# A change to a kernel

A Trainium2 kernel in raw Bass. Each change is traced through the code before it is run; then its result is given, and at the end why.

## The inputs

From the reference program:

~~~python
D_MODEL = 1024
BATCH = 1
SEQ = 256
DEPTH = 2
CHUNK = 64
D_MIX = D_MODEL
D_POOL = D_MIX // 2
POOL_WINDOWS = (2, 4, 8, 16)
N_POOL_GROUPS = len(POOL_WINDOWS)
POOL_GROUP = D_POOL // N_POOL_GROUPS
D_MLSTM = D_MIX - D_POOL
N_MLSTM_HEADS = 4
MLSTM_HEAD_DIM = D_MLSTM // N_MLSTM_HEADS
CONV_WIDTH = 4
D_IN = D_POOL + 4 * D_MLSTM + 2 * N_MLSTM_HEADS
D_FF_DENSE = ((8 * D_MODEL // 3 + 127) // 128) * 128
N_EXPERTS = 8
TOP_K = 2
D_FF_EXPERT = 7 * D_MODEL // 2
N_DENSE_LAYERS = (DEPTH + 1) // 2
N_MOE_LAYERS = DEPTH // 2
ALPHA = (2 * DEPTH) ** 0.25
BETA = (8 * DEPTH) ** -0.25
LN_EPS = 1e-5
kernel_name = "hybrid_pool_mlstm_moe_deepnorm"
_drawn_inputs = setup_inputs
def setup_inputs(seed: int = 0) -> dict:
    key = jax.random.key(seed)
    ks = jax.random.split(key, 24)
    f32 = jnp.float32
    H = N_MLSTM_HEADS
    nrm = lambda k, shape, scale: jax.random.normal(k, shape, f32) * scale
    x = nrm(ks[0], (BATCH, SEQ, D_MODEL), 1.0)
    w_in = nrm(ks[1], (DEPTH, D_MODEL, D_IN), D_MODEL ** -0.5)
    gate_bias0 = jnp.concatenate([jnp.zeros((H,), f32), jnp.linspace(3.0, 6.0, H, dtype=f32)])
    b_gates = gate_bias0[None, :] + nrm(ks[2], (DEPTH, 2 * H), 0.1)
    conv_w = nrm(ks[3], (DEPTH, CONV_WIDTH, 2 * D_MLSTM), CONV_WIDTH ** -0.5)
    conv_b = nrm(ks[4], (DEPTH, 2 * D_MLSTM), 0.02)
    pool_w = nrm(ks[5], (DEPTH, N_POOL_GROUPS, POOL_GROUP, POOL_GROUP), POOL_GROUP ** -0.5)
    pool_scale = 1.0 + nrm(ks[6], (DEPTH, D_POOL), 0.1)
    mlstm_g = 1.0 + nrm(ks[7], (DEPTH, D_MLSTM), 0.1)
    w_out = nrm(ks[8], (DEPTH, D_MIX, D_MODEL), BETA * D_MIX ** -0.5)
    ln1_g = 1.0 + nrm(ks[9], (DEPTH, D_MODEL), 0.05)
    ln1_b = nrm(ks[10], (DEPTH, D_MODEL), 0.02)
    ln2_g = 1.0 + nrm(ks[11], (DEPTH, D_MODEL), 0.05)
    ln2_b = nrm(ks[12], (DEPTH, D_MODEL), 0.02)
    wg_dense = nrm(ks[13], (N_DENSE_LAYERS, D_MODEL, D_FF_DENSE), D_MODEL ** -0.5)
    wu_dense = nrm(ks[14], (N_DENSE_LAYERS, D_MODEL, D_FF_DENSE), D_MODEL ** -0.5)
    wd_dense = nrm(ks[15], (N_DENSE_LAYERS, D_FF_DENSE, D_MODEL), BETA * D_FF_DENSE ** -0.5)
    w_router = nrm(ks[16], (N_MOE_LAYERS, D_MODEL, N_EXPERTS), D_MODEL ** -0.5)
    b_router = nrm(ks[17], (N_MOE_LAYERS, N_EXPERTS), 0.01)
    wg_exp = nrm(ks[18], (N_MOE_LAYERS, N_EXPERTS, D_MODEL, D_FF_EXPERT), D_MODEL ** -0.5)
    wu_exp = nrm(ks[19], (N_MOE_LAYERS, N_EXPERTS, D_MODEL, D_FF_EXPERT), D_MODEL ** -0.5)
    wd_exp = nrm(ks[20], (N_MOE_LAYERS, N_EXPERTS, D_FF_EXPERT, D_MODEL), BETA * D_FF_EXPERT ** -0.5)
    return {"x": x, "w_in": w_in, "b_gates": b_gates, "conv_w": conv_w, "conv_b": conv_b,
            "pool_w": pool_w, "pool_scale": pool_scale, "mlstm_g": mlstm_g, "w_out": w_out,
            "ln1_g": ln1_g, "ln1_b": ln1_b, "ln2_g": ln2_g, "ln2_b": ln2_b,
            "wg_dense": wg_dense, "wu_dense": wu_dense, "wd_dense": wd_dense,
            "w_router": w_router, "b_router": b_router,
            "wg_exp": wg_exp, "wu_exp": wu_exp, "wd_exp": wd_exp}
def setup_inputs(seed=0):
    import zlib
    import numpy as np
    out = dict(_drawn_inputs(seed))
    spreads = {}
    factors = {'conv_b': 8.0, 'b_router': 18.616}
    for name, (base, spread) in spreads.items():
        noise = np.random.default_rng([zlib.crc32(name.encode()), seed]).standard_normal(out[name].shape)
        drawn = base * np.exp(spread * noise) if base else spread * noise
        out[name] = __import__('jax').numpy.asarray(drawn.astype(out[name].dtype))
    for name, factor in factors.items():
        out[name] = (out[name] * factor).astype(out[name].dtype)
    return out
~~~

## The kernel

This version passes the check below. Parts that the changes do not touch are left out, as marked.

~~~python
from contextlib import ExitStack
import numpy as np
import concourse.bass as bass
from concourse import mybir
F32 = mybir.dt.float32
F32R = mybir.dt.float32r
I32 = mybir.dt.int32
ALU = mybir.AluOpType
ACT = mybir.ActivationFunctionType
AX_X = mybir.AxisListType.X
P = 128
T = 256
TT = T // P
D = 1024
DK = D // P
HALF = 512
LAYERS = 2
HEADS = 4
DH = 128
GROUPS = 4
TAPS = 4
PAD = TAPS - 1
D_POOL = 512
D_MLSTM = 512
GATE_COL = D_POOL + 4 * D_MLSTM
F_DENSE = 2816
F_EXP = 3584
E = 8
TOP_K = 2
FBLK = 512
DENSE_BLOCKS = -(-F_DENSE // FBLK)
BLOCK_COLS = (2048, 1536)
EXP_BLOCKS = len(BLOCK_COLS)
QUARTER = tuple(w // 4 for w in BLOCK_COLS)
Q_CHUNKS = tuple(w // P for w in QUARTER)
B_CHUNKS = tuple(4 * n for n in Q_CHUNKS)
assert sum(BLOCK_COLS) == F_EXP
ALPHA = (2 * LAYERS) ** 0.25
# ... lines 39 to 47 stand in the diff
PAIRS = E // 2
CAP_A = ITEM_CAP[0::2]
BANKS_A = [c // SIDE for c in CAP_A]
UNIT = 2048
RAW = 7
HIGH = 4
SPLIT = 3
HI_AHEAD = HIGH - 1
AHEAD = SPLIT - 1
MIXER_KINDS = [(k, h) for k in "vqkpo" for h in range(2)] + [("w", h) for h in range(4)]
MIXER_UNITS = len(MIXER_KINDS)
DENSE_CHUNKS = F_DENSE // P
DENSE_LAST = DENSE_CHUNKS - 4 * (DENSE_BLOCKS - 1)
assert DENSE_LAST == 2
EUNIT = 4096
PER_UNIT = 2
DOWN_PER = EUNIT // D
GATE_UNITS = DK // PER_UNIT
DOWN_UNITS = tuple(n // DOWN_PER for n in B_CHUNKS)
ITEM_UNITS = EXP_BLOCKS * 2 * GATE_UNITS + sum(DOWN_UNITS)
def block_order(blocks):
    out = []
    for b in range(blocks):
        out += [("g", b), ("u", b)]
        if b:
            out.append(("d", b - 1))
    return out + [("d", blocks - 1)]
DENSE_ORDER = [(k, b, h) for k, b in block_order(DENSE_BLOCKS) for h in range(2 if b < DENSE_BLOCKS - 1 else 1)]
def block_phases(p, b):
    g, d = range(GATE_UNITS), range(DOWN_UNITS[b])
    if (p, b) == (PAIRS - 1, EXP_BLOCKS - 1):
        return [("A", "g", g), ("B", "g", g[:1]), ("A", "u", g), ("B", "g", g[1:]), ("A", "d", d), ("B", "u", g), ("B", "d", d)]
    return [("A", "g", g), ("B", "g", g), ("A", "u", g), ("B", "u", g), ("A", "d", d), ("B", "d", d)]
UNITS = [(p, b, stream, kind, q) for p in range(PAIRS) for b in range(EXP_BLOCKS)
         for stream, kind, qs in block_phases(p, b) for q in qs]
N_UNITS = len(UNITS)
AT = {u: n for n, u in enumerate(UNITS)}
EXTRA = [(kind, b, q) for b in range(EXP_BLOCKS) for kind in "gud"
         for q in range(DOWN_UNITS[b] if kind == "d" else GATE_UNITS)]
assert N_UNITS == 2 * PAIRS * ITEM_UNITS and len(EXTRA) == ITEM_UNITS
def turned_a_after(p, b):
    return ("B", "g", 2) if (p, b) == (PAIRS - 1, EXP_BLOCKS - 1) else ("B", "u", 0)
def turned_b_after(p, b):
    return ("B", "u", GATE_UNITS - 1) if (p, b) == (PAIRS - 1, EXP_BLOCKS - 1) else ("A", "d", 0)
# ... lines 92 to 119 left out
SPLIT_PAIR = CAP_A.index(FULL)
# ... lines 121 to 126 left out
    slot, use, before, times = {}, {}, {}, [0] * RING
# ... lines 128 to 146 left out
C_IOTA = C_ONES + T
# ... lines 148 to 155 left out
R_LN = {(1, "g"): 0, (1, "b"): 16, (2, "g"): 32, (2, "b"): 48}
R_CONVB, R_POOLS, R_MG, R_CONVW = 64, 80, 88, 96
class Steps:
    def __init__(self, eng, sem, base=0):
        self.eng, self.sem, self.base, self.n = eng, sem, base, 0
    def add(self, ins):
        ins.then_inc(self.sem, 1)
# ... lines 163 to 165 left out
    def then(self, ins):
        self.add(ins)
        self.wait()
def build(nc, x_rows, x_cols, front, wgu_0, wgu_1, wd_exp, gates_d, pool_d, ln_d, par_d, consts, out):
    with ExitStack() as ctx:
# ... lines 171 to 174 left out
        with ExitStack() as front_only:
# ... lines 176 to 182 left out
            parts = ahead_sb("parts", [P, 5 * D])
# ... lines 184 to 186 left out
        ring_end = sb("ring_end", [P, D])
        assert (RAW + SPLIT + HIGH + 2) * UNIT + 5 * D == RING * EUNIT + D
        tokens = sb("tokens", [P, TT, D])
        work = sb("work", [P, TT, D])
        y_q = sb("y_q", [P, 3, D // 4])
# ... lines 192 to 211 left out
        at = [0]
# ... lines 213 to 240 left out
        ln_old, ln_new = (shaped(arena[:, n:n + 2 * D], [2, D]) for n in (at[0] - 2 * D, 2048))
        ln_last = shaped(ring[LN_SLOT][:, 0:2 * D], [2, D])
        ln_mid = shaped(arena[:, ARENA - 2 * D:ARENA], [2, D])
        ln_rows = {1: ln_old, 2: ln_mid, 3: ln_new}
        rows = carve([4, T])
        u_raw = rows
        qkT = carve([8, T])
        yT = qkT
        r_i, r_f, r_l, r_m = (rows[0:HEADS, n, :] for n in range(4))
# ... lines 250 to 261 left out
        def picks_of(cap):
            return shaped(ring_end[:, 0:TT * (cap + NARROW)], [TT, cap + NARROW])
        pick_x = shaped(ring_end[:, 0:TT * P], [TT, P])
        scat = shaped(ring_end[:, D - 2 * T:], [2, T])
        assert TT * (FULL + NARROW) + 2 * T <= D
# ... lines 267 to 269 left out
        y_a = carve([D])
        esg_n = carve([2, HALF])
        eh_n = carve([B_CHUNKS[0], NARROW])
        xg_n = carve([DK, NARROW])
# ... lines 274 to 277 left out
        def slots_of(p):
            return slots_in[p == SPLIT_PAIR]
# ... lines 280 to 307 left out
        same = on_side([E, E])
# ... lines 309 to 324 left out
        psum = ctx.enter_context(nc.psum_tensor("bank", [P, 8, HALF], F32))
        bank = [psum[:, n, :] for n in range(8)]
# ... lines 327 to 330 left out
        iota = cst[:, C_IOTA:C_IOTA + P]
# ... lines 332 to 351 left out
        warm_ready, xf_dve, xlo_ready, absf_ready, rows_ready, conv_ready, v_ready, cols_ready, arg_ready, w_ready, \
            ypool_ready, vones_ready, hvar_ready, h_ready, ym_ready, ylo_ready, var_ready, xhat_ready, dh_ready, \
            dlo_ready, logit_ready, chosen_ready, eh_ready, xgfirst_ready, xglo_ready, elo_ready, part_done, ya_placed, \
            acc_done, out_ready, steps, count_ready, pick_a, pick_b, pickc_ready, cur_ready, order_ready, table_ready = map(sem, (
# ... lines 356 to 359 left out
                "out_ready", "steps", "count_ready", "pick_a", "pick_b", "pickc_ready", "cur_ready",
# ... lines 361 to 387 left out
        Y_PARTS = [(slice(None), slice(0, 2)), (slice(None), slice(2, 4))] + \
                  [(slice(None), slice(GROUPS, 8), slice(t * P, (t + 1) * P)) for t in range(TT)]
# ... lines 390 to 401 left out
        WORK_A, GATE_B, UP_B = 0, 4, 6
        EXTRA_TURNS = EXP_BLOCKS * FULL // SIDE
# ... lines 404 to 465 left out
        def turns_extra(j, b, n):
            return j * EXTRA_TURNS + (MAIN_TURNS + FULL // SIDE * b + n)
# ... lines 468 to 471 left out
        def _(sp):
# ... lines 473 to 479 left out
            for n in range(4):
                c = slice(n * FBLK, (n + 1) * FBLK)
# ... lines 482 to 509 left out
            for n in LOADS:
                p, b, stream, kind, q = UNITS[n]
                if (p, stream) not in experts:
# ... lines 513 to 515 left out
                    experts[p, stream] = order_at(slice(at_e, at_e + 1))
# ... lines 517 to 536 left out
            for q in range(4):
                t, n = divmod(q, 2)
                c = slice(n * HALF, (n + 1) * HALF)
# ... lines 540 to 543 left out
        def _(pool):
# ... lines 545 to 576 left out
            def convs(l):
                pool.wait_ge(absf_ready, l + 1)
                for n, c in enumerate(POOL_CONVS):
# ... lines 580 to 584 left out
                    for j in range(1, TAPS):
                        st.then(g.tensor_scalar(prod_pool, zqk[:, c, j:j + T], par_col(("conv_w", j), l, c), None,
                                                ALU.mult))
                        ins = g.tensor_tensor(acc, acc, prod_pool, ALU.add)
                        if j < TAPS - 1:
                            st.then(ins)
                        else:
                            ins.then_inc(convp_ready, 1)
# ... lines 593 to 619 left out
        def _(act):
# ... lines 621 to 632 left out
            def round_first(n):
                act.wait_ge(first_in[n], 16)
                c = slice(n * FBLK, (n + 1) * FBLK)
# ... lines 636 to 658 left out
            def mixer(l):
# ... lines 660 to 664 left out
                for t in range(TT):
                    rows = slice(64 * t, 64 * t + HEADS)
                    ins = a.activation(r_i[:, t * P:(t + 1) * P], bank[6][rows, 0:P], ACT.Identity, bias=gate_b[rows, l:l + 1])
                ins.then_inc(gate_i, 1)
# ... lines 669 to 813 left out
            def take_first():
                act.wait_ge(first_mm, 1)
                a.copy(gathered_of(CAP_A[0])[:, 0:4, :].rearrange("p k c -> p (k c)"),
                       bank[FIRST_BANKS[0]][:, 0:4 * CAP_A[0]]).then_inc(xg_ready, 1)
# ... lines 818 to 820 left out
            def take_both(p, q):
                cap = CAP_A[p]
                act.wait_ge(gather_a, gathered(p, q)[0])
                ks = slice(2 * q, 2 * q + 2)
                both = bank[GATHER_BANK][:, 0:2 * (cap + NARROW)].rearrange("p (k c) -> p k c", k=2)
# ... lines 826 to 829 left out
            def hidden_side(p, b, n):
                at_e = hidden_of(CAP_A[p], b).rearrange("p (j c) t -> p c j t", j=4)[:, :, :, n * SIDE:(n + 1) * SIDE]
                a.copy(at_e, bank[WORK_A + n][:, 0:QUARTER[b]].rearrange("p (c j t) -> p c j t", j=4, t=SIDE)) \
                    .then_inc(eha_ready, 1)
            def hidden_full(b, n):
                at_e = hidden_of(FULL, b)[:, n * Q_CHUNKS[b]:(n + 1) * Q_CHUNKS[b], :]
# ... lines 836 to 858 left out
            def hidden_narrow(i, b):
                act.wait_ge(eturn_b, i + 1)
                for n in range(2):
                    at_e = eh_n[:, 0:B_CHUNKS[b], :].rearrange("p (h m c) t -> p m c h t", h=2, m=2)[:, n]
                    ins = a.copy(at_e, bank[GATE_B + n][:, 0:QUARTER[b]].rearrange("p (c h t) -> p c h t", h=2, t=NARROW))
                ins.then_inc(ehn_ready, 1)
            def experts():
                for n, (p, b, stream, kind, q) in enumerate(UNITS):
                    i, step = EXP_BLOCKS * p + b, (stream, kind, q)
                    last = p == PAIRS - 1
# ... lines 869 to 885 left out
                    if b == 0 and step == ("A", "d", DOWN_UNITS[b] - 1):
                        act.wait_ge(unit_done, done(n))
                        if CAP_A[p] == FULL:
                            a.copy(shaped(y_a, [2, HALF]), banks_of(SUM_A, 2, HALF)).then_inc(ysa_first, 1)
                        else:
                            a.copy(y_q[:, 0:BANKS_A[p], :], banks_of(SUM_A, BANKS_A[p], D // 4)).then_inc(ysa_first, 1)
# ... lines 892 to 901 left out
            def extra(j):
                act.wait_ge(gather_a, j + (4 * (PAIRS - 1) + 1))
                a.copy(shaped(xg, [2, HALF]), banks_of(FIRST_BANKS[0], 2, HALF)).then_inc(xg_ready, 1)
                for u, (kind, b, q) in enumerate(EXTRA):
                    if kind == "g" and q == GATE_UNITS - 1:
                        act.wait_ge(unit_done, done_extra(j, u))
                        act.wait_ge(eturn_a, turns_extra(j, b, 0))
                        if b == 0:
                            act.wait_ge(scat_mm, 4 * j + 4 * (PAIRS - 1))
# ... lines 911 to 918 left out
                act.wait_ge(st_mm, j + (PAIRS + 1))
# ... lines 920 to 933 left out
        def _(dve):
# ... lines 935 to 950 left out
            def subtract_first(n):
                dve.wait_ge(hi_first, n + 1)
                c = slice(n * FBLK, (n + 1) * FBLK)
# ... lines 954 to 965 left out
            def x_low_half(s, t, n):
                dve.wait_ge(xhi_ready, x_half(s, t, n))
                at_x = (slice(None), slice(4 * n, 4 * n + 4), slice(t * P, (t + 1) * P))
# ... lines 969 to 973 left out
            def mixer(l):
# ... lines 975 to 989 left out
                for t in range(TT):
                    rows = slice(64 * t + 32, 64 * t + 32 + HEADS)
                    st.add(v.tensor_scalar(r_f[:, t * P:(t + 1) * P], bank[6][rows, 0:P], gate_b[rows, l:l + 1], None, ALU.add))
# ... lines 993 to 1009 left out
                def conv(c):
# ... lines 1011 to 1016 left out
                    for j in range(1, TAPS):
                        ins = v.scalar_tensor_tensor(out=acc, in0=zqk[:, c, j:j + T],
                                                     scalar=par_col(("conv_w", j), l, c), in1=acc,
                                                     op0=ALU.mult, op1=ALU.add)
                        if j < TAPS - 1:
                            st.then(ins)
                        else:
                            ins.then_inc(conv_ready, 1)
# ... lines 1025 to 1074 left out
                def head_stats(t):
# ... lines 1076 to 1084 left out
                    for h in range(HEADS):
                        ins = v.bn_aggr(hmv[:, t, h, :], hstats[:, t, h, :])
                        if h < HEADS - 1:
                            st.add(ins)
                        else:
                            ins.then_inc(hvar_ready, 1)
# ... lines 1091 to 1117 left out
            def residual_half(s, t, n):
                c = slice(n * HALF, (n + 1) * HALF)
# ... lines 1120 to 1131 left out
            def dense():
# ... lines 1133 to 1138 left out
                def hidden_lo(b, t):
                    n = dense_chunks(b)
                    dve.wait_ge(dhi_ready, TT * b + t + 1)
                    at_h = (slice(None), b % 2, slice(0, n), slice(t * P, (t + 1) * P))
# ... lines 1143 to 1190 left out
            def router_residual(t, n):
                c = slice(n * HALF, (n + 1) * HALF)
# ... lines 1193 to 1224 left out
            row_scaled(0)
            row_shifted(0)
            for n in range(2):
                router_residual(1, n)
            dve.wait_ge(routsum_mm, 1)
            st.add(v.tensor_scalar(rout_sum, bank[2][:, 0:E], -1.0, None, ALU.mult))
            st.add(v.tensor_tensor(rout_c, bank[2][:, E:2 * E], rout_b[:], ALU.add))
            router_stats(1)
            row_scaled(1)
            for t in range(TT):
                logit_of(t)
            st.wait()
            for t in range(TT):
                lj = logit[:, t, :].unsqueeze(1).to_broadcast([P, E, E])
                le = logit[:, t, :].unsqueeze(2).to_broadcast([P, E, E])
                st.add(v.tensor_tensor(gt[:, t], lj, le, ALU.is_gt))
                st.add(v.tensor_tensor(eq[:, t], lj, le, ALU.is_equal))
            st.wait()
            lt = cst[:, C_LT:C_LT + E * E].rearrange("p (e j) -> p e j", e=E)
            for t in range(TT):
                st.add(v.tensor_tensor(eq[:, t], eq[:, t], lt, ALU.mult))
            st.wait()
            st.then(v.tensor_tensor(gt.rearrange("p t e j -> p (t e j)"), gt.rearrange("p t e j -> p (t e j)"),
                                    eq.rearrange("p t e j -> p (t e j)"), ALU.add))
            st.then(v.tensor_reduce(rank.rearrange("p t e -> p (t e)"), gt.rearrange("p t e j -> p (t e) j"),
                                    AX_X, ALU.add))
            v.tensor_scalar(chosen.rearrange("p t e -> p (t e)"), rank.rearrange("p t e -> p (t e)"),
                            TOP_K - 0.5, None, ALU.is_lt).then_inc(chosen_ready, 1)
            row_shifted(1)
            dve.wait_ge(chosen_ready, 1)
            st.then(v.tensor_reduce(top, logit, AX_X, ALU.max))
            v.tensor_scalar(top, top, -1.0, None, ALU.mult).then_inc(logit_ready, 1)
            st.add(v.tensor_copy(vals[:, 2 * TT, :], cst[:, C_CE:C_CE + E]))
            dve.wait_ge(pos_mm, 1)
            st.then(v.scalar_tensor_tensor(out=posm.rearrange("p t e -> p (t e)"), in0=bank[0][:, 2 * E:4 * E],
                                           scalar=1.0, in1=chosen.rearrange("p t e -> p (t e)"),
                                           op0=ALU.add, op1=ALU.mult))
            st.then(v.tensor_scalar(posm, posm, -1.0, None, ALU.add))
            def wide_picks(cap, slot_of):
                for t in range(TT):
                    v.tensor_scalar(picks_of(cap)[:, t, 0:cap], iota[:, 0:cap], slot_of(t), None, ALU.is_equal) \
                        .then_inc(pick_a, 1)
            def narrow_picks(cap, slot_of):
                for t in range(TT):
                    v.tensor_scalar(picks_of(cap)[:, t, cap:], iota[:, 0:NARROW], slot_of(t), None, ALU.is_equal) \
                        .then_inc(pick_b, 1)
            def wide_slots(p, slot_of, combine_of):
                for t in range(TT):
                    v.tensor_scalar(slots_of(p)[:, 0, t, :], iota, slot_of(t), combine_of(t), ALU.is_equal, ALU.mult) \
                        .then_inc(pickc_ready, 1)
            def narrow_slots(p, slot_of, combine_of):
                twice = iota[:, 0:NARROW].unsqueeze(1).to_broadcast([P, 2, NARROW])
                for t in range(TT):
                    v.tensor_scalar(slots_of(p)[:, 1, t, :].rearrange("p (a c) -> p a c", a=2), twice, slot_of(t),
                                    combine_of(t), ALU.is_equal, ALU.mult).then_inc(pickc_ready, 1)
            wide_picks(CAP_A[0], lambda t: posm[:, t, 0:1])
            def each(x, n):
                return x.unsqueeze(1).to_broadcast([P, n, E])
            def item_order():
                dve.wait_ge(pos_mm, 2)
                v.tensor_copy(count, bank[1][:, 0:E]).then_inc(count_ready, 1)
                dve.wait_ge(count_ready, 1)
                st.then(v.tensor_tensor(key, count, cst[:, C_BIG:C_BIG + E], ALU.add))
                st.add(v.tensor_tensor(above, each(key, E), key.unsqueeze(2).to_broadcast([P, E, E]), ALU.is_gt))
                st.then(v.tensor_tensor(same, each(key, E), key.unsqueeze(2).to_broadcast([P, E, E]), ALU.is_equal))
                st.then(v.tensor_tensor(same, same, lt, ALU.mult))
                st.then(v.tensor_tensor(above, above, same, ALU.add))
                st.then(v.tensor_reduce(place, above, AX_X, ALU.add))
                st.then(v.tensor_tensor(sel, each(place, E), cst[:, C_RANK:C_RANK + E].unsqueeze(2)
                                        .to_broadcast([P, E, E]), ALU.is_equal))
                st.then(v.tensor_tensor(above, sel, each(cst[:, C_CE:C_CE + E], E), ALU.mult))
                st.then(v.tensor_reduce(order_f, above, AX_X, ALU.add))
                v.tensor_copy(order_int[:, 2:E + 2], order_f).then_inc(order_ready, 1)
            item_order()
            def combine_weights():
                dve.wait_ge(expo_ready, 2)
                st.then(v.tensor_tensor(comb, expo, chosen, ALU.mult))
                st.then(v.tensor_reduce(esum, comb, AX_X, ALU.add))
                st.then(v.reciprocal(esum, esum))
                for t in range(TT):
                    st.add(v.tensor_scalar(comb[:, t, :], comb[:, t, :], esum[:, t:t + 1], None, ALU.mult))
                st.wait()
            def item_tables():
                combine_weights()
                for k in range(E):
                    st.add(v.tensor_tensor(prod[:, k], vals, each(sel[:, k, :], 5), ALU.mult))
                st.then(v.tensor_tensor(same, sel, each(count, E), ALU.mult))
                st.add(v.tensor_reduce(item_tab[:, 0:E, :].rearrange("p k c -> p (k c)"),
                                       prod.rearrange("p k c e -> p (k c) e"), AX_X, ALU.add))
                st.then(v.tensor_reduce(held[:, 0:E], same, AX_X, ALU.add))
                narrow_picks(CAP_A[0], lambda t: item_tab[:, 1, t:t + 1])
            def over_tables():
                st.add(v.tensor_copy(oval[:, :, 0:E], item_tab[:, 0:E, :].rearrange("p k c -> p c k")))
                for n, k in enumerate(SECOND):
                    st.add(v.tensor_copy(oval[:, :, E + n], item_tab[:, k, :]))
# ... lines 1320 to 1324 left out
                st.add(v.tensor_tensor(oval[:, 0:TT, :], oval[:, 0:TT, :],
                                       caps.unsqueeze(1).to_broadcast([P, TT, CANDIDATES]), ALU.subtract))
                st.then(v.tensor_tensor_scan(frank, cst[:, C_ONES:C_ONES + CANDIDATES], flag, 0.0, ALU.mult, ALU.add))
                st.then(v.tensor_tensor(osel, frank.unsqueeze(1).to_broadcast([P, MAX_OVER, CANDIDATES]),
                                        iota[:, 1:MAX_OVER + 1].unsqueeze(2).to_broadcast([P, MAX_OVER, CANDIDATES]),
                                        ALU.is_equal))
                st.then(v.tensor_tensor(osel, osel, flag.unsqueeze(1).to_broadcast([P, MAX_OVER, CANDIDATES]), ALU.mult))
                for j in range(MAX_OVER):
                    st.add(v.tensor_tensor(oprod[:, j], oval, osel[:, j, :].unsqueeze(1).to_broadcast([P, 5, CANDIDATES]),
# ... lines 1334 to 1339 left out
                dve.sem_inc(table_ready, 1)
            def build(p, step, last):
                if step == STEP_SLOTS_MADE:
                    dve.wait_ge(eturn_a, turns_before(p, 1))
                    wide_slots(p, lambda t: item_tab[:, 2 * p, t:t + 1], lambda t: item_tab[:, 2 * p, TT + t:TT + t + 1])
                    narrow_slots(p, lambda t: item_tab[:, 2 * p + 1, t:t + 1],
                                 lambda t: item_tab[:, 2 * p + 1, TT + t:TT + t + 1])
                elif step == STEP_PICKS and not last:
                    wide_picks(CAP_A[p + 1], lambda t: item_tab[:, 2 * p + 2, t:t + 1])
                    narrow_picks(CAP_A[p + 1], lambda t: item_tab[:, 2 * p + 3, t:t + 1])
            def add_scattered(scattered, n, q, sums, first):
                t, half = divmod(q, 2)
                dve.wait_ge(scattered, n)
                c = slice(half * HALF, (half + 1) * HALF)
                if first:
                    v.scalar_tensor_tensor(out=work[:, t, c], in0=tokens[:, t, c], scalar=ALPHA, in1=sums[:, :],
                                           op0=ALU.mult, op1=ALU.add).then_inc(acc_done, 1)
                else:
                    v.tensor_tensor(work[:, t, c], work[:, t, c], sums[:, :], ALU.add).then_inc(acc_done, 1)
            def hidden(gates, sums):
                v.tensor_tensor(gates, gates, sums, ALU.mult).then_inc(eh_ready, 1)
            def hidden_low(b):
                for n in range(4):
                    dve.wait_ge(eha_ready, turns_before(SPLIT_PAIR, b) + n + 1)
                    cs = slice(n * Q_CHUNKS[b], (n + 1) * Q_CHUNKS[b])
                    v.tensor_tensor(eh_lo[:, cs, :].rearrange("p c t -> p (c t)"), bank[WORK_A + n][:, 0:QUARTER[b]],
                                    eh_hi[:, cs, :].rearrange("p c t -> p (c t)").bitcast(F32), ALU.subtract) \
                        .then_inc(elo_ready, 1)
            def gathered_low(q):
                dve.wait_ge(xg_ready, gathered(SPLIT_PAIR, q)[1])
                ks = slice(2 * q, 2 * q + 2)
                both = bank[GATHER_BANK][:, 0:2 * (FULL + NARROW)].rearrange("p (k c) -> p k c", k=2)
                v.tensor_tensor(xg_lo[:, ks, :], both[:, :, 0:FULL], xg_hi[:, ks, :].bitcast(F32), ALU.subtract) \
                    .then_inc(xglo_ready, 1)
            def split_low(n):
                if n not in SPLIT_ORDINAL:
                    return
                o = SPLIT_ORDINAL[n]
                p, b, stream, kind, q = UNITS[n]
                for part in range(PARTS):
                    dve.wait_ge(hi_ready, part_count(o, part))
                    v.tensor_tensor(low_of(n, part, kind, b), part_of(n, part, kind, b), high_of(part, kind, b).bitcast(F32), ALU.subtract) \
                        .then_inc(lo_ready, 1)
            def place_sums(p):
                dve.wait_ge(ysa_ready, p + 1)
                for g in range(BANKS_A[p]):
                    for j in range(4):
                        ins = v.tensor_copy(y_a[g * SIDE:(g + 1) * SIDE, j * (D // 4):(j + 1) * (D // 4)],
                                            y_q[j * SIDE:(j + 1) * SIDE, g, :])
                ins.then_inc(ya_placed, 1)
            def experts():
                for n, (p, b, stream, kind, q) in enumerate(UNITS):
                    i, step = EXP_BLOCKS * p + b, (stream, kind, q)
                    last = p == PAIRS - 1
                    split_low(n + SPLIT_AHEAD)
                    if step == ("A", "u", GATE_UNITS - 1):
                        dve.wait_ge(unit_done, done(n))
                        dve.wait_ge(esilu, 2 * i + 1)
                        hidden(gates_of(BANKS_A[p], b), banks_of(WORK_A, BANKS_A[p], QUARTER[b]))
                    if step == ("B", "u", GATE_UNITS - 1):
                        dve.wait_ge(unit_done, done(n))
                        dve.wait_ge(esilu, 2 * i + 2)
                        hidden(esg_n[:, :, 0:QUARTER[b]], banks_of(UP_B, 2, QUARTER[b]))
                    if b == EXP_BLOCKS - 1 and step == ("A", "d", DOWN_UNITS[b] - 1):
                        dve.wait_ge(unit_done, done(n))
                        dve.wait_ge(ysa_first, p + 1)
                        if CAP_A[p] == FULL:
                            two = shaped(y_a, [2, HALF])
                            v.tensor_tensor(two, two, banks_of(SUM_A, 2, HALF), ALU.add).then_inc(ysa_ready, 1)
                            dve.wait_ge(ysa_ready, p + 1)
                            dve.sem_inc(ya_placed, 1)
                        else:
                            v.tensor_tensor(y_q[:, 0:BANKS_A[p], :], y_q[:, 0:BANKS_A[p], :],
                                            banks_of(SUM_A, BANKS_A[p], D // 4), ALU.add).then_inc(ysa_ready, 1)
                            place_sums(p)
                    if b == EXP_BLOCKS - 1 and step == ("B", "d", DOWN_UNITS[b] - 1):
                        dve.wait_ge(unit_done, done(n))
                        dve.wait_ge(ysb_first, p + 1)
                        v.tensor_tensor(y_b, y_b, bank[SUM_B], ALU.add).then_inc(ysb_ready, 1)
                    if b == 0 and p and step in ADD:
                        for at_q in ADD[step]:
                            add_scattered(scat_mm, 4 * (p - 1) + at_q + 1, at_q, bank[SCATTER_BANKS[at_q]], p == 1)
                    if step == turned_a_after(p, b) and p == SPLIT_PAIR:
                        hidden_low(b)
                    if b == EXP_BLOCKS - 1 and p + 1 == SPLIT_PAIR and step in GATHER:
                        gathered_low(GATHER[step])
                    if b == 0:
                        build(p, step, last)
            def extra(j):
                v.tensor_copy(item_cur[:, 0:1, :], item_tab[:, bass.ds(j + E, 1), :]).then_inc(cur_ready, 1)
                dve.wait_ge(cur_ready, j + 1)
                for t in range(TT):
                    v.tensor_scalar(pick_x[:, t, :], iota, item_cur[:, 0, t:t + 1], None, ALU.is_equal).then_inc(pick_a, 1)
                for u, (kind, b, q) in enumerate(EXTRA):
                    if kind == "u" and q == GATE_UNITS - 1:
# ... lines 1435 to 1441 left out
                wide_slots(PAIRS, lambda t: item_cur[:, 0, t:t + 1], lambda t: item_cur[:, 0, TT + t:TT + t + 1])
                for q in range(4):
                    add_scattered(scat_mm, 4 * j + (4 * (PAIRS - 1) + q + 1), q, bank[SCATTER_BANKS[q]], False)
            dve.wait_ge(first_mm, 2)
            v.tensor_copy(gathered_of(CAP_A[0])[:, 4:8, :].rearrange("p k c -> p (k c)"),
                          bank[FIRST_BANKS[1]][:, 0:4 * CAP_A[0]]).then_inc(xgfirst_ready, 1)
# ... lines 1448 to 1465 left out
            def result(t, n):
                c = slice(n * HALF, (n + 1) * HALF)
# ... lines 1468 to 1482 left out
        def _(pe):
# ... lines 1484 to 1515 left out
            def x_parts(k, c=slice(None)):
                return x_hi[:, k, c], x_lo[:, k, c]
            def mixer(l):
                def chunks(kind, half, free=None, cs=range(4)):
# ... lines 1520 to 1522 left out
                    for c in cs:
                        if half == 0 and free is not None:
                            pe.wait_ge(*free(c))
                        for kk in range(4):
                            w = (slice(None), kk, slice(c * P, (c + 1) * P))
# ... lines 1528 to 1533 left out
                def gates():
# ... lines 1535 to 1539 left out
                    for k in range(DK):
                        for t in range(TT):
                            for g in range(2):
                                rows = slice((2 * t + g) * 32, (2 * t + g) * 32 + HEADS)
                                last = mm(bank[6][rows, 0:P], gate_w[:, l, k, 32 * g:32 * g + HEADS], xf[:, t, k, :],
                                          start=k == 0, stop=k == DK - 1)
                    last.then_inc(gates_mm, 1)
                def values(t, halves_):
                    for half in halves_:
# ... lines 1549 to 1553 left out
                        for kk in range(4):
                            last = product(bank[t][:, :], x_parts(4 * half + kk, slice(t * P, (t + 1) * P)),
# ... lines 1556 to 1563 left out
                def first_values():
                    w = parts_of(0, FBLK)
                    for kk in range(4):
                        for t in range(TT):
# ... lines 1568 to 1573 left out
                            last = product(bank[t][:, :], x_parts(kk, slice(t * P, (t + 1) * P)),
# ... lines 1575 to 1593 left out
                for h in range(HEADS):
                    row = bank[(7, 4)[h // 2]][:, (h % 2) * T:(h % 2 + 1) * T]
                    mm(row, head_sel[:, h * P:(h + 1) * P], negm_hi, start=True, stop=False)
                    last = mm(row, head_sel[:, h * P:(h + 1) * P], negm_lo, start=False, stop=True)
# ... lines 1598 to 1630 left out
                def project(q, t):
                    w = parts_of(mixer_unit(l, "w", q), D)
                    for half in range(2):
                        for kk in range(2):
                            y = (slice(None), 2 * q + kk, slice(t * P, (t + 1) * P))
                            r = (slice(None), kk, slice(half * HALF, (half + 1) * HALF))
# ... lines 1637 to 1668 left out
            def dense():
                def gate_up(kind, b, half, t):
# ... lines 1671 to 1683 left out
                    for kk, k in enumerate(ks):
                        last = product(psum, x_parts(k, slice(t * P, (t + 1) * P)), (hi[:, kk, :], lo[:, kk, :]),
# ... lines 1686 to 1696 left out
                def down(b, half, t):
# ... lines 1698 to 1700 left out
                    w = parts_of(unit, D)
                    for n in range(2):
                        for jj in range(2):
                            j = 2 * half + jj
                            y = (slice(None), b % 2, j, slice(t * P, (t + 1) * P))
                            r = (slice(None), jj, slice(n * HALF, (n + 1) * HALF))
# ... lines 1707 to 1721 left out
                for unit in DENSE_ORDER[2:]:
                    kind, b, half = unit
                    if unit in last_units:
                        continue
# ... lines 1726 to 1737 left out
                            hidden_turn(DENSE_BLOCKS - 1)
            pe.wait_ge(warm_ready, 1)
            for _ in range(13):
                mm(bank[5][:, 0:P], work[:, 0, 0:P], work[:, 0, 0:P], start=True, stop=True)
            mixer(0)
            dense()
            mixer(1)
            def unread(n, psum):
                for _ in range(n):
                    mm(psum[:, 0:T], ident, cst[:, 0:T], start=True, stop=True)
            unread(2, bank[1])
            turn(3, 1)
            unread(2, bank[1])
            logits(1, range(DK))
            for _ in range(3):
                for c in range(0, P, 32):
                    mm(bank[1][c:c + 32, :], cst[:, c:c + 32], cst[:, 0:HALF], start=True, stop=True)
            pe.wait_ge(chosen_ready, 1)
            mm(bank[0][:, 2 * E:3 * E], tri, chosen[:, 0, :], start=True, stop=True)
            mm(bank[0][:, 3 * E:4 * E], ones, chosen[:, 0, :], start=True, stop=False)
            mm(bank[0][:, 3 * E:4 * E], tri, chosen[:, 1, :], start=False, stop=True).then_inc(pos_mm, 1)
            mm(bank[1][:, 0:E], ones, chosen[:, 0, :], start=True, stop=False)
            mm(bank[1][:, 0:E], ones, chosen[:, 1, :], start=False, stop=True).then_inc(pos_mm, 1)
            for _ in range(3):
                mm(bank[2][:, 0:T], ident, cst[:, 0:T], start=True, stop=True)
            def gather(picks, ks, sums, width):
                for at_k, k in enumerate(ks):
                    for t in range(TT):
                        last = mm(sums[:, at_k * width:(at_k + 1) * width], tokens[:, t, k * P:(k + 1) * P], picks[:, t, :],
                                  start=t == 0, stop=t == TT - 1)
                return last
            def gather_pair(p, q):
                if q == 0:
                    pe.wait_ge(pick_a, TT * (p + 1))
                    pe.wait_ge(pick_b, TT * (p + 1))
                    pe.wait_ge(scat_ready, p)
                else:
                    pe.wait_ge(xg_ready, gathered(p, q - 1)[1])
                    if p == SPLIT_PAIR:
                        pe.wait_ge(xglo_ready, q)
                gather(picks_of(CAP_A[p]), range(2 * q, 2 * q + 2), bank[GATHER_BANK], CAP_A[p] + NARROW).then_inc(gather_a, 1)
            def gather_narrow():
                pe.wait_ge(pick_b, TT)
                gather(picks_of(CAP_A[0])[:, :, CAP_A[0]:], range(DK), bank[FIRST_B_BANK], NARROW).then_inc(gather_b, 1)
            def scatter_wide(q, p, sums, start):
                t, n = divmod(q, 2)
                rows = slice(0, CAP_A[p])
                mm(sums, scat[rows, 0, t * P:(t + 1) * P], y_a[rows, n * HALF:(n + 1) * HALF], start=start, stop=False)
            def scatter_narrow(q, sums):
                t, n = divmod(q, 2)
                rows = slice(n * NARROW, (n + 1) * NARROW)
                return mm(sums, scat[rows, 1, t * P:(t + 1) * P], y_b[rows, :], start=False, stop=True)
            def scatter_tokens(q):
                t, n = divmod(q, 2)
                mm(bank[TAIL_BANKS[q]], ident, work[:, t, n * HALF:(n + 1) * HALF], start=True, stop=False)
            def products_full(w, b, kind, q):
                if kind == "d":
                    for jj in range(DOWN_PER):
                        j = DOWN_PER * q + jj
                        for n in range(2):
                            last = mm(bank[SUM_A + n], hidden_of(FULL, b)[:, j, :], w[:, jj * D + n * HALF:jj * D + (n + 1) * HALF],
                                      start=j == 0, stop=j == B_CHUNKS[b] - 1)
                else:
                    for kk in range(PER_UNIT):
                        k = PER_UNIT * q + kk
                        for n in range(4):
                            c0 = kk * BLOCK_COLS[b] + n * QUARTER[b]
                            last = mm(bank[WORK_A + n][:, 0:QUARTER[b]], gathered_of(FULL)[:, k, :], w[:, c0:c0 + QUARTER[b]],
                                      start=k == 0, stop=k == DK - 1)
                last.then_inc(unit_done, 1)
            def products_split(n, b, kind, q):
                o = SPLIT_ORDINAL[n]
                for part in range(PARTS):
                    pe.wait_ge(lo_ready, part_count(o, part))
                    hi, lo = high_of(part, kind, b), low_of(n, part, kind, b)
                    if kind == "d":
                        j = DOWN_PER * q + part
                        for m in range(2):
                            c = slice(m * HALF, (m + 1) * HALF)
                            last = product(bank[SUM_A + m], (eh_hi[:, j, :], eh_lo[:, j, :]), (hi[:, c], lo[:, c]),
                                           j == 0, j == B_CHUNKS[b] - 1)
                    else:
                        k = PER_UNIT * q + part // 2
                        for m in range(2):
                            c = slice(m * QUARTER[b], (m + 1) * QUARTER[b])
                            last = product(bank[WORK_A + part % 2 * 2 + m][:, 0:QUARTER[b]], (xg_hi[:, k, :], xg_lo[:, k, :]),
                                           (hi[:, c], lo[:, c]), k == 0, k == DK - 1)
                    if part < PARTS - 1:
                        last.then_inc(part_done, 1)
                last.then_inc(unit_done, 1)
            def products_sides(w, p, b, kind, q):
                cap = CAP_A[p]
                if kind == "d":
                    for jj in range(DOWN_PER):
                        c = DOWN_PER * q + jj
                        for g in range(BANKS_A[p]):
                            left = hidden_of(cap, b)[:, c, g * SIDE:(g + 1) * SIDE]
                            for j in range(4):
                                c0 = jj * D + j * (D // 4)
                                last = mm(bank[SUM_A + g][j * SIDE:(j + 1) * SIDE, 0:D // 4], left, w[:, c0:c0 + D // 4],
                                          start=c == 0, stop=c == B_CHUNKS[b] - 1)
                else:
                    for kk in range(PER_UNIT):
                        k = PER_UNIT * q + kk
                        for g in range(BANKS_A[p]):
                            left = gathered_of(cap)[:, k, g * SIDE:(g + 1) * SIDE]
                            for j in range(4):
                                c0 = kk * BLOCK_COLS[b] + j * QUARTER[b]
                                last = mm(bank[WORK_A + g][j * SIDE:(j + 1) * SIDE, 0:QUARTER[b]], left, w[:, c0:c0 + QUARTER[b]],
# ... lines 1847 to 1854 left out
            def unit_narrow(n, b, kind, q):
                pe.wait_ge(*landing(n))
                w = ring[SLOT[n]]
                if kind == "d":
                    for jj in range(DOWN_PER):
                        j = DOWN_PER * q + jj
                        for h in range(2):
                            c0 = jj * D + h * HALF
                            last = mm(bank[SUM_B][h * NARROW:(h + 1) * NARROW, :], eh_n[:, j, :], w[:, c0:c0 + HALF],
                                      start=j == 0, stop=j == B_CHUNKS[b] - 1)
                else:
                    for kk in range(PER_UNIT):
                        k = PER_UNIT * q + kk
                        for m in range(2):
                            for h in range(2):
                                c0 = kk * BLOCK_COLS[b] + (2 * h + m) * QUARTER[b]
                                last = mm(bank[(GATE_B if kind == "g" else UP_B) + m][h * NARROW:(h + 1) * NARROW, 0:QUARTER[b]],
# ... lines 1872 to 1918 left out
            def experts():
                for n, (p, b, stream, kind, q) in enumerate(UNITS):
                    i, step = EXP_BLOCKS * p + b, (stream, kind, q)
                    last = p == PAIRS - 1
# ... lines 1923 to 1931 left out
                    if (p, b) == (PAIRS - 1, EXP_BLOCKS - 1) and step == ("B", "u", GATE_UNITS - 1):
                        pe.wait_ge(acc_done, 4 * (PAIRS - 1))
                        pe.wait_ge(ysa_ready, PAIRS)
# ... lines 1935 to 1951 left out
                    if b == 0 and step == STEP_SLOTS:
                        pe.wait_ge(pickc_ready, 2 * TT * p + 2 * TT)
                        for m in range(2):
                            for t in range(TT):
                                c = (m * TT + t) * P
                                turned_slots = tr(bank[GATHER_BANK][:, c:c + P], slots_of(p)[:, m, t, :], ident)
# ... lines 1958 to 1960 left out
                    if (p, b) == (PAIRS - 1, EXP_BLOCKS - 1):
                        if step == ("B", "u", GATE_UNITS - 1):
                            pe.wait_ge(ya_placed, PAIRS)
                            scatter_tokens(3)
                            scatter_wide(0, PAIRS - 1, bank[TAIL_BANKS[0]], start=False)
                        elif step == ("B", "d", 0):
                            for at_q in range(1, 4):
                                scatter_wide(at_q, PAIRS - 1, bank[TAIL_BANKS[at_q]], start=False)
            def extra(j):
                pe.wait_ge(pick_a, TT * j + TT * (PAIRS + 1))
# ... lines 1971 to 1973 left out
                pe.wait_ge(xg_ready, j + (4 * (PAIRS - 1) + 2))
# ... lines 1975 to 1986 left out
                pe.wait_ge(pickc_ready, TT * j + (2 * TT * PAIRS + TT))
                for t in range(TT):
                    turned_slots = tr(bank[GATHER_BANK][:, t * P:(t + 1) * P], slots_of(PAIRS)[:, 0, t, :], ident)
                turned_slots.then_inc(st_mm, 1)
                pe.wait_ge(scat_ready, j + (PAIRS + 1))
# ... lines 1992 to 1996 left out
                pe.wait_ge(acc_done, 4 * j + 4 * PAIRS)
            pe.wait_ge(pick_a, TT)
            pe.wait_ge(tokens_ready, TT * 3)
            for n in range(2):
                gather(picks_of(CAP_A[0])[:, :, 0:CAP_A[0]], range(4 * n, 4 * n + 4), bank[FIRST_BANKS[n]], CAP_A[0]) \
# ... lines 2002 to 2005 left out
            pe.wait_ge(ysb_ready, PAIRS)
# ... lines 2007 to 2009 left out
            with pe.If(0 < n_over):
# ... lines 2011 to 2015 left out
                for q in range(4):
                    scatter_tokens(q)
                    scatter_wide(q, PAIRS - 1, bank[TAIL_BANKS[q]], start=False)
                    scatter_narrow(q, bank[TAIL_BANKS[q]]).then_inc(tail_mm, 1)
def constant_table():
# ... lines 2021 to 2029 left out
    c[:, C_RANK:C_RANK + E] = ITEM_RANK
    c[:, C_CAP:C_CAP + CANDIDATES] = ITEM_CAP + [ITEM_CAP[k] + FULL for k in SECOND]
# ... lines 2032 to 2035 left out
def layout(x, w_in, b_gates, conv_w, conv_b, pool_w, pool_scale, mlstm_g, w_out, ln1_g, ln1_b, ln2_g, ln2_b,
           wg_dense, wu_dense, wd_dense, w_router, b_router, wg_exp, wu_exp, wd_exp):
    tok = x[0].reshape(TT, P, D)
    x_rows = tok.transpose(1, 0, 2).reshape(P, TT * D)
# ... lines 2040 to 2060 left out
    wd = wd_exp[0].reshape(E, sum(DOWN_UNITS), DOWN_PER, P, D).transpose(0, 1, 3, 2, 4) \
# ... lines 2062 to 2068 left out
    rows = [(R_LN[1, "g"], ln1_g), (R_LN[1, "b"], ln1_b), (R_LN[2, "g"], ln2_g), (R_LN[2, "b"], ln2_b),
            (R_CONVB, conv_b), (R_POOLS, pool_scale), (R_MG, mlstm_g), (R_CONVW, conv_w)]
    for c, w in rows:
# ... lines 2072 to 2079 left out
def kernel(**inputs):
# ... lines 2081 to 2088 left out
    out = nc.dram_tensor("out", (1, T, D), F32, kind="ExternalOutput").ap()
# ... lines 2090 to 2092 left out
~~~

## The check

Each version is built for the chip and then run in the instruction-level simulator with its race detector on. The run must end, and the outputs must be finite and agree with the reference within bounds. A version can fail by a data race, a semaphore race, a deadlock, NaN or inf, wrong values, a read of memory that it has not written, or a refusal by the build. The simulator fills memory that was never written with NaN and refuses most reads of bytes that still belong to an earlier tile.

## Change 1, to the kernel above

~~~diff
--- before.py
+++ after.py
@@ -39,9 +39,9 @@
 EPS = 1e-5
 QK_SCALE = DH ** -0.5
 FULL, NARROW, SIDE = 128, 64, 32
-ITEM_CAP = [96, NARROW, 96, NARROW, FULL, NARROW, 96, NARROW]
-ITEM_RANK = [0, 4, 2, 5, 1, 6, 3, 7]
-SECOND = (0, 2)
+ITEM_CAP = [96, NARROW, NARROW, NARROW, FULL, NARROW, 96, NARROW]
+ITEM_RANK = [0, 4, 3, 5, 1, 6, 2, 7]
+SECOND = (0, 6)
 CANDIDATES = E + len(SECOND)
 MAX_OVER = 5
 MAX_ITEMS = E + MAX_OVER
~~~

### Trace

1. One hunk.
- `ITEM_CAP[2]` goes from 96 to 64, so `CAP_A` = [96, 64, 128, 96] and `BANKS_A` = [3, 2, 4, 3]. This touches `picks_of`, `gathered_of`, `hidden_of`, `y_q`, the banks `WORK_A`, `SUM_A`, `GATHER_BANK`, the `eha_ready`/`eturn_a` counts and `C_CAP`.
- `ITEM_RANK` swaps: item 2 takes place 3, item 6 takes place 2 (`C_RANK`, `sel`, `order_int`).
- `SECOND` (0, 2) becomes (0, 6): `C_CAP` tail, `oval[:, :, E + n]`. `CANDIDATES` stays 10.

2. Constants. `SPLIT_PAIR = CAP_A.index(FULL)` is 2 before and after. `UNITS` does not depend on the caps. `CAP_A[0]` stays 96, so `take_first` and the first gathers keep `4 * 96` = 384 columns. The printed assert `TT * (FULL + NARROW) + 2 * T <= D` is 896 <= 1024, unchanged. Lines 92 to 119, 121 to 126 and 128 to 146 are left out.

3. Pair 1 with cap 64. `picks_of(64)` is 2 × 128 columns of `ring_end`. `wide_picks` writes `0:64`, `narrow_picks` writes `64:128`, so every column that `gather_pair` reads is written. `gather` writes `GATHER_BANK` columns 0:128 and 128:256, and `take_both` reads `0:2 * (cap + NARROW)` = 0:256. `pick_a` and `pick_b` still rise by TT per pair: waits 4 at p = 1, 8 at p = 3.

4. `products_sides` at p = 1 runs g = 0, 1 on `bank[WORK_A + g]` and `bank[SUM_A + g]`, with `left` columns 0:32 and 32:64. `y_q` has 3 rows and `0:BANKS_A[p]` takes 2. `place_sums` writes `y_a` partitions 0:64, and `scatter_wide` reads `rows = slice(0, CAP_A[p])` = 0:64, so no unwritten row is read. One `unit_done` and one `ya_placed` increment remain per unit and per pair.

5. Do turn counts shift? `hidden_side` increments `eha_ready` once per n. The turn waits go through `turns_before` and `MAIN_TURNS`, the operands through `gathered_of` and `hidden_of`; the definitions of all four are left out. The printed lines that pair 1 runs pass `cap`, `p` or `CAP_A[p]` to the functions among them as arguments and hold no literal 96.

6. Which experts are ranked? `key = count + C_BIG`, `place` counts the keys above, and `sel[k]` matches `place` to `ITEM_RANK[k]`. Item 0 is gathered with `posm[:, t, 0:1]` before `item_order`, and `order_int` is written from index 2 upward. This reads as expert 0 being pinned to place 0, so places 1 to 7 rank experts 1 to 7 by count. The `C_BIG` values are left out. `ITEM_RANK` remains a permutation of 0..7.

7. Capacity by place. Before: place 0: 96, 1: 128, 2: 96, 3: 96, 4 to 7: 64, sum 672. After: 96, 128, 96 (item 6), 64 (item 2), 64 × 4, sum 640. Only place 3 loses capacity.

8. Second candidates cover tokens beyond cap + 128: `ITEM_CAP[k] + FULL` gives 224 for item 0 and 224 for item 6. Before, item 2 had place 2 and cap 96. After, item 6 has place 2 and cap 96. The same two places are covered with the same thresholds, and `oval[:, :, E + n]` reads `item_tab[:, 6, :]`, written by the `tensor_reduce` into `item_tab[:, 0:E, :]`. Could item 2 need a second? That takes more than 192 tokens at place 3, hence at places 1 to 3 alike: 579 > 512 = 256 × 2, impossible. Place 1 covers 128 + 128 = 256.

9. Can flags exceed `MAX_OVER = 5`? `osel` keeps only `frank` values 1..5, so a sixth flagged candidate would lose its tokens. Before, six flags needed at least 4 × 65 for places 4 to 7, 97 + 97 for places 2 and 3, and place 1 >= 97: 551 > 512. After: places 2 to 7 flagged need 97 + 5 × 65 plus place 1 >= 97, 519 > 512, excluded. Places 0 and 3 to 7 flagged need 97 + 5 × 65 + places 1 and 2 >= 65 each, 552, excluded. Place 0 twice (225) plus four of places 3 to 6 needs six experts >= 65, which exceeds 512. Places 1 to 6 flagged need 129 + 97 + 4 × 65 = 486 <= 512, leaving at most 26 tokens for expert 0 and place 7 together. That set is now possible in principle.

10. Is it likely here? `b_router` has a spread of 0.01 × 18.616 ≈ 0.19 against logits of spread about 1 (normalised tokens times `D_MODEL ** -0.5` weights). Counts centre on 64 with a spread of roughly 20. One expert above 128, six above 64 and two sharing 26 is far in the tail. The expected effect is one more flag when place 3 holds 65 to 96 tokens. `extra(j)` handles it through `item_tab[:, bass.ds(j + E, 1), :]` with 128 slots, and two of its counts, `4 * j + 4 * PAIRS` and `TT * j + TT * (PAIRS + 1)`, are free of the caps.

11. Weighing. The printed lines show no certain fault. The riskiest new access is pair 1's scatter of `y_a` with only 64 rows placed, closed by `rows = slice(0, CAP_A[p])`. Next comes a sixth overflow, which the drawn inputs make unlikely. The left-out helpers of step 5 stay unverified for cap 64. The forecast is a pass.

Verdict before the run: it passes the check (chance of passing: 77 in 100).

### Result

The version failed with a data race.

~~~text
PsumBankConflict: PSUM bank conflict (core 0): PE WRITE(bank) and the earlier PE WRITE(bank) both use PSUM bank 5, partitions 0-31, and nothing orders them: the earlier instruction is PE instruction #3962 and engine PE is only synchronized with PE instructions through #3936. PSUM collision: two Tensor Engine matmuls from different row tiles (stationary operands at SBUF partitions 0 and 64, tiling mode 64x128) write the same PSUM bank quadrant (partitions 0-127 and 0-127) without ordering. The PE array runs different row tiles of one tiling mode concurrently; on trn2 this is NRT error 1004 (PSUM_COLLISION) at 4 or more fp32 columns per matmul and silently wrong sums at 1-2 columns.
Prior Instruction I-8479 :  PE Matmult out=[dt.float32@bank_set+2560:[[4096, 128], [1, 512]]] in=[dt.float32@arena_set+5632:[[9429, 64], [1, 512]], dt.float32@ring_end_set+512:[[1024, 64], [1, 128]]] start_tensor_calc=True stop_tensor_calc=False tile_size=(64, 128) tile_position=(0, 0) 
Current Instruction I-8481 :  PE Matmult out=[dt.float32@bank_set+2560:[[4096, 128], [1, 512]]] in=[dt.float32@arena_set+612160:[[9429, 64], [1, 512]], dt.float32@ring_end_set+66304:[[1024, 64], [1, 128]]] start_tensor_calc=False stop_tensor_calc=True tile_size=(64, 128) tile_position=(64, 0)  update:S[scat_mm]++1
~~~

## Trying a fix

Both message lines are matmuls into `bank` offset 2560, bank 5. I-8479 reads `ring_end` 512, which is `scat[0:64, 0, 0:P]`; I-8481 reads 66304 = 64 × 1024 + 768, which is `scat[64:128, 1, 0:P]`. They are `scatter_wide` and `scatter_narrow` of q = 1 for pair 1. `ITEM_CAP[2]` = 64 shrank `rows` from 0:96 to 0:64, so the wide matmul became row tile 0 of the narrow one's 64x128 mode. q = 3 has the same slip.

The wide matmul must leave that mode. Taking 96 rows does so, as pair 0 does, but `wide_slots` compares with all of `iota`, so `scat` rows 64 to 95 can select overflow tokens. `y_a` must therefore be zero there. `place_sums` can write that before `ya_placed`. Bounding both at these two places covers every q.

~~~diff
--- before.py
+++ after.py
@@ -1383,4 +1383,6 @@
             def place_sums(p):
                 dve.wait_ge(ysa_ready, p + 1)
+                if CAP_A[p] == NARROW:
+                    v.memset(y_a[NARROW:NARROW + SIDE, :], 0.0)
                 for g in range(BANKS_A[p]):
                     for j in range(4):
@@ -1782,5 +1784,5 @@
             def scatter_wide(q, p, sums, start):
                 t, n = divmod(q, 2)
-                rows = slice(0, CAP_A[p])
+                rows = slice(0, max(CAP_A[p], NARROW + SIDE))
                 mm(sums, scat[rows, 0, t * P:(t + 1) * P], y_a[rows, n * HALF:(n + 1) * HALF], start=start, stop=False)
             def scatter_narrow(q, sums):
~~~

A 96-row wide matmul and a 64-row narrow one already follow each other at pair 0 without a conflict. The zeroed `y_a` rows add nothing whatever `scat` selects, and the `scat_mm` waits at b = 0 put pair 0's reads before the memset. No count changes. The risks are the left-out copies into `scat`, left-out helpers at cap 64, and a value fault hidden by the early stop. They weigh less than the matched pattern. Chance of passing: 82 in 100.

The patched version passed the check.

The run confirms that the two scatters no longer collide and the values agree; it was not made on a chip. The patch cures the fault and keeps the change; it adds a `memset` and reads 32 more rows. "The wide matmul must leave that mode" is false: a wait between the two, or both on the same rows, would do. That the `memset` is needed is not proven: no run left it out.

## Why change 1 failed

The rule stands in the message and in the Trainium skill, "PSUM — Partial Sum Buffer": TensorE writes from different row tiles of one tiling mode into one bank quadrant collide. At 512 columns a chip would raise error 1004 (not run). Before the change the wide operand had 96 or 128 rows, which cannot be a 64-row tile, so it never shared the narrow one's mode.

The trace in hindsight. Step 4 reached the line and asked one question of it: "`scatter_wide` reads `rows = slice(0, CAP_A[p])` = 0:64, so no unwritten row is read." Step 11 then took that line as what closes the riskiest access, though it causes the fault. Both assumed that the row count of a matmul operand matters only for coverage. No step visited `scatter_narrow`, printed directly below, which adds into the same `sums` with `start=False`; the printed tail loop shows the two issued back to back on one bank. That loop is for the last pair, whose cap is 96; the calls for pair 1 stand in left-out lines, and the message shows them.

Step 9's earlier minimum of 551 is not the tightest: places 1 to 6 needed 129 + 97 + 97 + 3 × 65 = 518, still above 512. The sixth overflow that the change makes possible is untouched by the patched version.

To carry over. When a change alters the partition count of a matmul's operands, list the other matmuls that write the same PSUM bank next to it and compare row count and start partition. Two matmuls from different row tiles of one tiling mode, such as 64-row ones starting at partitions 0 and 64, that write one bank and quadrant need a wait or an explicit drain between them, separate banks or quadrants, the same row tile, or a change to one of them that takes it out of that mode.
